# A change to a kernel

A Trainium2 kernel in Tile. Each change is traced through the code before it is run; then its result is given, and at the end why.

## The inputs

From the reference program:

~~~python
D_MODEL = 1024
BATCH = 1
SEQ = 1024
DEPTH = 1
DEC_BATCH = 1
DEC_SEQ = 64
PAST_LEN = 256
CHUNK = 64
N_SB_HEADS = 8
SB_HEAD_DIM = D_MODEL // N_SB_HEADS
D_SB = N_SB_HEADS * SB_HEAD_DIM
SB_BLOCK = 128
N_SG_GROUPS = 4
D_SG = D_MODEL
SG_GROUP_DIM = D_SG // N_SG_GROUPS
SG_CHUNK = 128
N_MEM = 256
N_MEM_HEADS = 4
MEM_HEAD_DIM = D_MODEL // N_MEM_HEADS
D_MEMQ = N_MEM_HEADS * MEM_HEAD_DIM
N_BRANCH = 3
D_FF = -(-8 * D_MODEL // (3 * 256)) * 256
IN_SIZES = (D_SB, D_SB, D_SB, D_SG, D_SG, D_MEMQ)
D_IN = sum(IN_SIZES) + N_BRANCH * D_MODEL
EPS = 1e-6
kernel_name = "stickbreak_gmlp_memory_stream_encoder"
_first_inputs = setup_inputs
_narrow_inputs = setup_inputs
~~~

The reference program's inputs, by name, type and shape:

~~~text
x_prompt: float32 [1, 1024, 1024]
x_sample: float32 [1, 64, 1024]
cache_sb_k: float32 [1, 1, 256, 8, 128]
cache_sb_v: float32 [1, 1, 256, 8, 128]
cache_mem_k: float32 [1, 1, 256, 4, 256]
cache_mem_v: float32 [1, 1, 256, 4, 256]
mem_prompt: float32 [1, 256, 1024]
g_pre_mix: float32 [1, 1024]
w_in: float32 [1, 1024, 9216]
b_gate: float32 [1, 3072]
ln_sg_g: float32 [1, 1024]
ln_sg_b: float32 [1, 1024]
w_spatial: float32 [1, 4, 128, 128]
b_spatial: float32 [1, 4, 128]
g_mem: float32 [1, 1024]
w_mem_kv: float32 [1, 1024, 2048]
w_branch: float32 [1, 3, 1024, 1024]
w_out: float32 [1, 1024, 1024]
g_post_mix: float32 [1, 1024]
g_pre_ffn: float32 [1, 1024]
w_ffn_in: float32 [1, 1024, 5632]
w_ffn_out: float32 [1, 2816, 1024]
g_post_ffn: float32 [1, 1024]
~~~

## The kernel

This version passes the check below. Parts that the changes do not touch are left out, as marked.

~~~python
import math
from contextlib import ExitStack
import concourse.bass as bass
import concourse.tile as tile
from concourse import mybir
from concourse.masks import make_identity
from concourse._compat import with_exitstack
F32 = mybir.dt.float32
F32R = mybir.dt.float32r
AF = mybir.ActivationFunctionType
ALU = mybir.AluOpType
AX = mybir.AxisListType
P = 128
T = 1088
HT = 544
D = 1024
D_FF = 2816
EPS = 1e-6
PAST = 256
# ... lines 20 to 57 left out
class Engine:
    def __init__(self, clocks, name, engine):
        self.clocks, self.name, self.engine = clocks, name, engine
    def __getattr__(self, op):
        fn = getattr(self.engine, op)
        def call(*a, **k):
# ... lines 64 to 66 left out
            if "out" not in k:
                outs.append(rest.pop(0))
# ... lines 69 to 111 left out
    def at(self, *tiles):
        return max([self.wrote.get(x.tensor.name, (0,))[0] for x in tiles], default=0) + self.LATENCY
# ... lines 114 to 124 left out
def encoder_layer(
    ctx: ExitStack,
    tc: tile.TileContext,
    x_prompt, x_sample, cache_sb_k, cache_sb_v, cache_mem_k, cache_mem_v, mem_prompt,
# ... lines 129 to 132 left out
):
    clocks = Clocks()
    clock, at = clocks.t, clocks.at
# ... lines 136 to 139 left out
    arena = ctx.enter_context(tc.tile_pool(name="arena", bufs=1))
# ... lines 141 to 143 left out
    def nm(s):
        cnt[0] += 1
        return f"{s}_{cnt[0]}"
    def A(shape, dt=F32, s="a"):
        return arena.tile(shape, dt, tag="s", name=nm(s), bufs=NSLOT)
    def U(shape, dt=F32, s="u"):
        return arena.tile(shape, dt, tag="u", name=nm(s), bufs=NSMALL)
# ... lines 151 to 162 left out
    def dtile(shape, s):
        return dram.tile(shape, F32, tag=s, name=s)
    def f32(ap):
        return ap.bitcast(F32)
    def f32r(ap):
        return ap.bitcast(F32R)
    def load(dst, src):
        nc.sync.dma_start(dst, src)
    def store(dst, src):
        nc.sync.dma_start(dst, src)
    def act(out, in_, f=AF.Copy, **kw):
        nc.scalar.activation(out, in_, f, **kw)
    def sub(out, a, b):
        nc.vector.tensor_tensor(out, a, b, op=ALU.subtract)
# ... lines 177 to 183 left out
    def split(src, hi, lo):
        n = math.prod(list(src.shape)[1:])
        if src.space == bass.MemoryType.SB and lighter(src, n, DVE_BIAS + 0.07 + 0.00057 * n):
            nc.vector.tensor_copy(hi, src)
        else:
            act(hi, src)
        sub(lo, src, f32(hi))
# ... lines 191 to 198 left out
    make_identity(tc.nc, ident)
    mhalf = keep.tile([P, 1], F32, tag="mhalf", name="mhalf")
    nc.vector.memset(mhalf, -0.5)
    cols = keep.tile([P, 80], F32, tag="cols", name="cols")
    c_gmem, c_gpre, c_gffn, c_lng, c_lnb = [cols[:, 8 * i:8 * i + 8] for i in range(5)]
    c_gate = cols[:, 40:64]
    c_gpm, c_gpf = cols[:, 64:72], cols[:, 72:80]
    vlast = keep.tile([P, 8, 9], F32, tag="vlast", name="vlast")
    ones1 = keep.tile([P, 1], F32, tag="ones1", name="ones1")
    nc.vector.memset(ones1, 1.0)
    memk = [dtile([P, 1024], f"memk{h}") for h in range(4)]
    memv = [dtile([P, 1024], f"memv{h}") for h in range(4)]
    mqT = [[dtile([P, T], f"mqT{r}{p}") for p in "hl"] for r in range(8)]
# ... lines 212 to 218 stand in the diff
    gsc = [dtile([P, T], f"gsc{r}") for r in range(24)]
    osc = [dtile([8, P, T], f"osc{i}") for i in range(3)]
    x2sc = dtile([T, D], "x2sc")
    fS = {n: [dtile([P, 512], f"f{n}_{k}") for k in range(11)] for n in ("A11", "A12", "A22", "S1", "S2", "S3", "S4")}
    sS = [dtile([P, 11, 64], f"sS{h}") for h in range(2)]
    due = []
    streams = []
    BACK = [BACKLOG_MEM]
    def later(n, fn, src=()):
        due.append((max([clock[e] for e in ("pe", "act", "dve")]) + 2.5 * n if n else at(*src), fn))
    def tick(all_=False):
        t = max(clock[e] for e in ("pe", "act", "dve"))
        i = 0
        while i < len(due):
            if all_ or due[i][0] <= t:
                due.pop(i)[1]()
            else:
                i += 1
    def stream(*stages):
        st = list(stages)
        streams.append(st)
        return st
    def background(gen, gap, gate=lambda: True):
        last = [clock["pe"]]
        def do():
            last[0] = clock["pe"]
            try:
                next(gen)
                return True
            except StopIteration:
                return False
        stream(("pe", lambda: last[0] + gap if gate() else None, do))
    def go(st):
        again = st[0][2]()
        if again is not True:
            st.pop(0)
# ... lines 255 to 257 left out
    def ready(t):
        best, now = None, None
        for st in streams:
            eng, need, _, *rank = st[0]
# ... lines 262 to 316 left out
    def get_wop0():
        for _ in range(2):
# ... lines 319 to 321 left out
    def wop(fn, *rs):
        wops.append(fn)
# ... lines 324 to 328 left out
    def run(n):
        for _ in range(n):
            ws, fn = steps[pos[0]]
            pos[0] += 1
            tiles = [get_wop(w) for w in ws]
            fn(tiles)
            for w in ws:
                wop_t.pop(w, None)
    def raw_load(srcs, nk):
        def f():
            r = A([P, nk, 256], F32, "raw")
            w = 256 // len(srcs)
            for i, s in enumerate(srcs):
                load(r[:, :, i * w:(i + 1) * w], s.rearrange("(k p) m -> p k m", p=P))
            return r
        raws.append(f)
# ... lines 345 to 349 left out
    X = {}
    def x_alloc(name, s):
        n = SUBS[s][1]
        X[name, s] = (A([P, 4, n], F32R, f"Xh{name}{s}"), A([P, 4, n], F32R, f"Xl{name}{s}"))
    PCOL = {"a": (224, 512), "b": (512, 768), "ab": (224, 768)}
    TCOL = {"a": (0, 288), "b": (288, 544), "ab": (0, 544)}
    def strassen_unit(halves, consume, phases=("ab",)):
# ... lines 357 to 362 left out
        def mk(name):
            def f():
# ... lines 365 to 367 left out
                if name == "S2":
                    s["S1"], s["S2"] = U([P, 4, P]), U([P, 4, P])
                    add(s["S1"], blk("21"), blk("22"))
                    sub(s["S2"], s["S1"], blk("11"))
                elif name == "S3":
                    s["S3"] = U([P, 4, P])
                    sub(s["S3"], blk("11"), blk("21"))
                elif name == "S4":
                    s["S4"] = U([P, 4, P])
                    sub(s["S4"], blk("12"), s["S2"])
# ... lines 378 to 380 left out
        def products(subs):
# ... lines 382 to 384 left out
            def product(w, xname, post):
                def f(tiles):
                    wt = tiles[0] if tiles else st.pop("w" + w)
# ... lines 388 to 391 left out
                    for s in subs:
                        c0, c1 = PCOL[s]
                        until(lambda: READY.get((xname, s), 0) >= SUBS[s][1])
                        xh, xl = X[xname, s]
                        fill(at(wt, xh, xl))
                        for k in range(4):
                            mm3(pt[:, c0:c1], wt[:, 0, k, :], wt[:, 1, k, :], xh[:, k, :], xl[:, k, :], k == 0, k == 3)
# ... lines 399 to 402 left out
                steps.append(([mk(w)] if subs == phases[0] else [], f))
            def C(m, t):
                return st["c"][m][:, t * HT + lo_:t * HT + hi_]
            def u():
                return U([P, HT])[:, lo_:hi_]
# ... lines 408 to 410 left out
            def p2(pt):
                if "c" not in st:
                    st["c"] = [A([P, T], F32, "c") for _ in range(2)]
# ... lines 414 to 426 left out
            def p4(pt):
                add(C(1, 0), pt, v["U3"])
                v.clear()
                if subs == phases[-1]:
                    consume(st.pop("c"))
# ... lines 432 to 441 left out
    def xchunk(k, t, s):
        xh, xl = X[f"B{k // 4 + 1}{t + 1}", s]
        return xh[:, k % 4, :], xl[:, k % 4, :]
    def conv_pair(parts, xf, halves, evac, post=None, pre=None):
# ... lines 446 to 451 left out
        for m in range(2):
            ws = [mk(i, m) for i in range(len(parts))]
            K = sum(nk for _, nk in parts)
            def f(tiles, m=m, K=K):
                if pre:
                    pre(m)
                for hi, chunks in enumerate(halves):
                    fill(psum_free("b"))
                    pt = PB()
                    for (t, s, out) in chunks:
                        k = 0
                        for i, (_, nk) in enumerate(parts):
# ... lines 464 to 472 left out
                    evac(m, hi, pt)
                    breathe()
                    if post:
                        post(m, hi)
            steps.append((ws, f))
# ... lines 478 to 484 left out
    def segs(i, prompt, sample):
        r = 0
        for t0, n in tile_rows(i):
            a = t0
            while a < t0 + n:
                e = min(t0 + n, 1024) if a < 1024 else t0 + n
                src = prompt[a:e, :] if a < 1024 else sample[a - 1024:e - 1024, :]
                yield src, r, e - a
# ... lines 493 to 496 left out
    def load_tile(i, prompt, sample, s="xt"):
        t = A([P, D], F32, s)[:nrows(i)]
        for src, r, n in segs(i, prompt, sample):
            load(t[r:r + n, :], src)
# ... lines 501 to 527 left out
    def tr4(d):
        src = d["x"]
        n = src.shape[0]
        for h in range(2):
# ... lines 532 to 534 left out
            yield slice(4 * h, 4 * h + 4), pt[:, :, :n]
# ... lines 536 to 548 left out
    READY = {}
    def form_stages(j, get, gcol):
# ... lines 551 to 554 left out
        def put(name, src):
            if (name, s) not in READY:
                x_alloc(name, s)
            hi, lo = X[name, s]
            split(src, hi[:, :, c:c + n], lo[:, :, c:c + n])
            READY[name, s] = READY.get((name, s), 0) + n
# ... lines 561 to 565 left out
        def f0():
            b0 = d["b0"] = (A if n == P else U)([P, 8, n], F32, "bt0")
# ... lines 568 to 570 left out
            else:
                b1 = d["b1"] = U([P, 8, n], F32, "bt1")
# ... lines 573 to 575 left out
        def f1():
            put("B11", d["b0"][:, :4])
            put("B21", d["b0"][:, 4:])
# ... lines 579 to 585 left out
        def f3():
            b11, b21, b12, b22 = v()
            sub(b11, b12, b11)
            t2 = d["t2"] = U([P, 4, n], F32, "t2")
            sub(t2, b22, b11)
            put("T2", t2)
        def f4():
            b11, b21, b12, b22 = v()
            psub(b12, b22, b12)
            sub(b21, b21, d.pop("t2"))
            put("T1", b11)
        def f5():
            b11, b21, b12, b22 = v()
            put("T3", b12)
        def f6():
            b11, b21, b12, b22 = v()
            put("B22", b22)
        def f7():
            put("T4", v()[1])
# ... lines 605 to 607 left out
        return [scale_stage(lambda: get(i0)), ("pe", tile_ready(i0), f0), ("dve", lambda: at(d["b0"]), f1)] + \
            ([scale_stage(lambda: get(2 * j + 1)), ("pe", tile_ready(2 * j + 1), f2)] if j < 4 else []) + \
            [from_b(k + 1, fn) for k, fn in enumerate((f3, f4, f5, f6, f7))]
    MH = {}
    def memkv_pair(h, kv):
        col = kv * D + h * 256
        parts = [([w_mem_kv[0, kh * 512:(kh + 1) * 512, col:col + 256]], 4) for kh in range(2)]
        st = {}
        def evac(m, hi, pt):
            if m == 0:
                st["t"] = U([P, 2, 256], F32, "mkT")
            act(st["t"][:, m, :], pt[:, :256])
            if m == 1:
                stream(("pe", lambda: max(at(st["t"]), psum_free("t")), fin))
        def fin():
# ... lines 623 to 627 left out
            o = U([P, 2, 256], F32, "mko")
            nc.vector.tensor_copy(o, pt)
            dst = mem_v_prompt if kv else mem_k_prompt
            hl = A([P, 2, 2, 256], F32R, "mhl")
            split(o if kv else t, hl[:, 0], hl[:, 1])
            def put():
                store(dst[0, 0, :, h, :].rearrange("(m p) d -> p m d", p=P), o)
                store((memv if kv else memk)[h], f32(hl).rearrange("p s m d -> p (s m d)"))
            later(0, put, (o, hl))
# ... lines 637 to 642 left out
    def win_halves(col):
        return [[w_in[0, kh * 512:(kh + 1) * 512, col:col + 256]] for kh in range(2)]
    def rows_out(dst, f=None):
        def g(p):
            def consume(c):
# ... lines 648 to 650 left out
                for m in range(2):
                    later(0, lambda m=m: store(dst[2 * p + m], c[m]), [c[m]])
            return consume
        return g
    def split_out(dst, c):
        hi = A([P, T], F32R, "rowh")
        act(hi, c)
        sub(c, c, f32(hi))
        later(0, lambda: store(dst[0], f32(hi)), [hi])
        later(0, lambda: store(dst[1], c), [c])
    def q_out(dst):
        def g(p):
            def consume(c):
                for m in range(2):
                    stream(("act", lambda m=m: at(c[m]), lambda m=m: split_out(dst[2 * p + m], c[m])))
            return consume
        return g
    def gates_out(p):
        def consume(c):
# ... lines 670 to 672 left out
            for m in range(2):
                later(0, lambda m=m: store(gsc[2 * p + m], c[m]), [c[m]])
        return consume
    def transposed(c, fin):
        o = A([P, 9, P], F32, "tm")
        def grp(q):
            def g():
                pt = PT()
                blocks = [0, 1, 2, 3] if q == 0 else [4, 5, 6, 7] if q == 1 else [8]
                for i, b in enumerate(blocks):
                    a = b * P if b < 8 else T - P
# ... lines 684 to 689 left out
        stream(*[("pe", lambda: max(at(c), psum_free("t")), grp(q)) for q in range(3)],
               ("sync", lambda: at(o), lambda: fin(o)))
    def tm_store(dst_p, dst_s, h, o):
        store(dst_p[0, 0, :, h, :].rearrange("(j p) d -> p j d", p=P), o[:, :8, :])
        store(dst_s[0, 0, :, h, :], o[64:, 8, :])
    def k_out(p):
        def consume(c):
            for m in range(2):
                h = 2 * p + m
                def fin(o, h=h, m=m):
                    tm_store(sb_k_prompt, sb_k_sample, h, o)
                    split_out(kT[h], c[m])
                transposed(c[m], fin)
        return consume
    def v_out(p):
        def consume(c):
            for m in range(2):
                h = 2 * p + m
                act(vlast[:, h, :8], c[m][:, :1024].rearrange("p (j q) -> p j q", j=8)[:, :, P - 1])
# ... lines 709 to 718 stand in the diff
        def ld():
# ... lines 720 to 733 stand in the diff
            sub(b[64:, 8, :], b[64:, 8, :], a[64:, 8, :])
        def sp():
            a, b = d["a"], d["b"]
            hi = A([P, 8, P], F32R, "vrh")
            act(hi, b[:, :8, :])
            sub(a[:, :8, :], b[:, :8, :], f32(hi))
            later(0, lambda: store(vS[h][0], f32(hi).rearrange("p j d -> p (j d)")), [hi])
            def put():
                store(v8S[h], b[64:, 8, :])
                store(vS[h][1], a[:, :8, :].rearrange("p j d -> p (j d)"))
                VD["stored"] += 1
            later(0, put, [a, b])
            d.clear()
        stream(("sync", lambda: 0 if VD["n"] == h and 1 in O_READY and pos[0] >= VD["at"] + VD_GAP else None, ld),
               ("dve", lambda: 0 if pos[0] >= d["p"] + VD_LAG else None, df), ("act", lambda: at(d["b"]), sp))
    def vg_out(p):
        def consume(c):
            for m in range(2):
                ct = 2 * p + m
                act(c[m], c[m], AF.Gelu_apprx_tanh)
                def fin(o, ct=ct):
                    store(vgS[:8, :, ct * P:(ct + 1) * P].rearrange("t p d -> p t d"), o[:, :8, :])
                    store(vgS[8, :64, ct * P:(ct + 1) * P], o[64:, 8, :])
                transposed(c[m], fin)
        return consume
    COL = {n: i * D for i, n in enumerate(["q", "k", "v", "u", "sv", "mq", "g"])}
# ... lines 760 to 762 left out
            strassen_unit(win_halves(COL[name] + p * 256), mk_(p))
    n_win = len(steps) - n_mem
    BR = [2, 1, 0]
    M = {}
    def load_o(b, t, s, gate=lambda: True):
        o0, n = SUBS[s]
        a = t * HT + o0
        for kh in range(2):
            d = {}
            def ld(kh=kh, d=d):
                r = d["r"] = A([P, 4, n], F32, "oraw")
                load(r, osc[b][kh * 4:kh * 4 + 4, :, a:a + n].rearrange("k p n -> p k n"))
            def sp(kh=kh, d=d):
                name = f"B{kh + 1}{t + 1}"
# ... lines 777 to 783 stand in the diff
        a = t * HT
        for s in "ab":
            o0, n = SUBS[s]
            for k2 in range(4):
                if t == 0:
                    XR[s, k2] = (A([P, 2, 2, n], F32R, "Xrh"), A([P, 2, 2, n], F32R, "Xrl"))
                hi, lo = XR[s, k2]
                for k in range(2):
                    split(M["acc"][2 * k2 + k][:, a + o0:a + o0 + n], hi[:, k, t, :], lo[:, k, t, :])
    def branch_pair(bi, b, p):
        parts = [([w_branch[0, b, kh * 512:(kh + 1) * 512, p * 256:p * 256 + 256]], 4) for kh in range(2)]
        def pre(m):
            g = M["g"] = A([P, T], F32, "grow")
            load(g, gsc[b * 8 + 2 * p + m])
        def evac(m, t, pt):
            c = 2 * p + m
            src = pt[:, 224:768]
            if t == 0 and bi == 0:
                M["acc"][c] = A([P, T], F32, "acc")
# ... lines 803 to 809 left out
        def post(m, t):
            if p == 3 and m == 1:
                if bi < 2:
                    for s in "ab":
                        for st in load_o(BR[bi + 1], t, s):
                            stream(*st)
                else:
                    merged_to_x(t)
        def xf(k, t, s):
            until(lambda: READY.get(("o", b, t, s, k // 4)))
# ... lines 820 to 822 left out
    for bi, b in enumerate(BR):
# ... lines 824 to 826 left out
    def post_stages(i, cols_y, rst, res_load, d, gate):
        n = nrows(i)
        def ld():
            d["x"] = res_load()
            d["y"] = cols_y()
        def tr():
            get_y, _ = d.pop("y")
# ... lines 834 to 840 left out
        return [("sync", lambda: 0 if gate() else None, ld),
# ... lines 842 to 844 left out
    def tile_cols(Y, i, c, pad_n=2):
# ... lines 846 to 849 left out
        pad = U([P, 8, 64], F32, "ypad")
        for q, y in enumerate(Y):
            act(pad[:, q * w:(q + 1) * w, :].rearrange("p m (t n) -> p m t n", t=2), y[:, :, :, a:a + 32])
        return lambda m: pad[:, m, :], [pad]
    def row_stats(tiles, sq, c, R):
        v = {}
        def cols_():
            for i in tiles:
# ... lines 858 to 860 left out
                else:
                    p = U([P, 2, 32], F32, "sqpad")
                    act(p, sq[:, :, a:a + 32])
                    v[i] = p.rearrange("p t n -> p (t n)")
        stream(("act", lambda: at(sq), cols_),
               ("pe", lambda: max(at(*v.values()), psum_free("t")), lambda: R.update(row_rms(tiles, v))))
    def row_rms(tiles, v):
        r = sm.tile([P, 5], F32, tag="rst5", name=nm("rst5"))
        t = PT()
        for n, i in enumerate(tiles):
# ... lines 871 to 877 left out
        return {i: r[:nrows(i), n:n + 1] for n, i in enumerate(tiles)}
    def mix_tail(js, Y, sq, c):
        H, R = {}, {}
        tiles = tiles_of(js)
        row_stats(tiles, sq, c, R)
        done = [0]
        for n, i in enumerate(tiles):
# ... lines 885 to 888 left out
            def keep_x2(i=i, d=d):
                def put(o=d["o"]):
                    r = 0
                    for t0, n in tile_rows(i):
                        store(x2sc[t0:t0 + n], o[r:r + n])
                        r += n
                later(0, put, [d["o"]])
# ... lines 896 to 903 left out
            stream(*st, (e1, n1, sq_))
        for j in js:
            stream(*form_stages(j, lambda i, pop=False: H.pop(i) if pop else H.get(i), c_gffn))
    def out_pair(s, c, n, js, p):
        parts = [([w_out[0, kh * 512:(kh + 1) * 512, p * 256:p * 256 + 256]], 4) for kh in range(2)]
        def evac(m_, hi, pt):
# ... lines 910 to 913 left out
            if m % 2 == 0:
                M["Y"].append(A([P, 2, 2, n], F32, "yT"))
# ... lines 916 to 926 left out
        if n > 128:
            def xf(k, t, s_):
                hi, lo = XR[s, k // 2]
                return hi[:, k % 2, t, c:c + n], lo[:, k % 2, t, c:c + n]
            conv_pair(parts, xf, [[(t, s, cols_of(512 * t, 512 * t + n)) for t in range(2)]], evac)
        else:
            def xf(k, t, s_):
                hi, lo = XR[s, k // 2]
                return hi[:, k % 2, :, c:c + n], lo[:, k % 2, :, c:c + n]
# ... lines 936 to 941 left out
    def forms(f, x):
        k = f % 11
        def put(names):
            for n, src in names:
                store(fS[n][k], src)
                STORED.add((n, k))
        def rows():
            put([("A12", x[:, :512]), ("A22", x[:, 512:1024])] if f >= 11 else [("A11", x[:, :512])])
            store(sS[f // 11][:, k], x[:, 1024:])
            STORED.add(f)
        later(0, rows, [x])
# ... lines 953 to 955 left out
        w, d = ROW.pop("x"), {}
        def s12():
            s = d["s"] = A([P, 2, 512], F32, "fsum")
            add(s[:, 0], w[:, 512:1024], x[:, 512:1024])
            sub(s[:, 1], s[:, 0], w[:, :512])
        def s34():
            s = d["t"] = A([P, 2, 512], F32, "fsum")
            sub(s[:, 0], w[:, :512], w[:, 512:1024])
            sub(s[:, 1], x[:, :512], d["s"][:, 1])
        stream(("dve", lambda: at(x), s12), ("sync", lambda: at(d["s"]), lambda: put([("S1", d["s"][:, 0]), ("S2", d["s"][:, 1])])),
               ("dve", lambda: at(d["s"]), s34),
               ("sync", lambda: at(d["t"]), lambda: put([("S3", d["t"][:, 0]), ("S4", d["t"][:, 1])])))
    def ffn_in_unit(f, phases):
        ca, cb = f * P, D_FF + f * P
        halves = [[w_ffn_in[0, kh * 512:(kh + 1) * 512, ca:ca + P], w_ffn_in[0, kh * 512:(kh + 1) * 512, cb:cb + P]]
                  for kh in range(2)]
# ... lines 972 to 982 left out
    def fout_sample_load(p1):
        small = A([P, 2, 3, 2, 64], F32R, "fs")
        for h in range(2):
            d = {}
            def lds(h=h, d=d):
                d["r"] = A([P, NK, 64], F32, "fsr")
                load(d["r"], sS[h])
            def sps(h=h, d=d):
                q = FO["s", h] = (A([P, 8, 2, 64], F32R, "fs"), small[:, h])
                for i, (a, n) in enumerate(((0, 8), (8, 3))):
                    split(d["r"][:, a:a + n], q[i][:, :n, 0], q[i][:, :n, 1])
                d.clear()
            stream(("sync", lambda h=h: 0 if pos[0] >= p1 + FS_GATE[h] and
                    all(f in STORED for f in range(h * NK, h * NK + NK)) else None, lds),
                   ("act", lambda d=d: at(d["r"]), sps))
    def fout_begin():
        sel = FO["sel"] = U([P, 2, 64], F32, "sel")
        for i in range(2):
            add(sel[:, i], ident[:, :64], ident[:, 64:])
    def w_raw(h, m, k):
        def f():
            if (h, k) not in FO:
                FO[h, k] = A([P, 2, 512], F32, "fw")
            load(FO[h, k][:, m], w_ffn_out[0, (h * NK + k) * P:(h * NK + k + 1) * P, m * 512:(m + 1) * 512])
            return FO[h, k][:, m]
        raws.append(f)
        return len(raws) - 1
    def a_raw(name, k):
        def f():
            until(lambda: (name, k) in STORED)
            x = U([P, 512], F32, "fa")
            load(x, fS[name][k])
            return x
        raws.append(f)
        return len(raws) - 1
    def fsplit(src, between=lambda: None):
# ... lines 1019 to 1021 left out
        sub(t[:, 1], src, f32(t[:, 0]))
# ... lines 1023 to 1027 left out
    def w_sum(name, k):
        t, b = FO[0, k], FO[1, k]
        if name == "p5":
            sub(t[:, 1], t[:, 1], t[:, 0])
        elif name == "p6":
            sub(b[:, 1], b[:, 1], t[:, 1])
        elif name == "p7":
            sub(t[:, 0], b[:, 1], t[:, 0])
        else:
            sub(b[:, 0], b[:, 0], b[:, 1])
    SUMS = {}
    for k in range(NK):
        for n, name in ((NK + 2 * k + 1, "p5"), (3 * NK + k, "p6"), (3 * NK + 6 + k, "p7"), (4 * NK + 6 + k, "p4")):
            SUMS.setdefault(n, []).append((name, k))
# ... lines 1042 to 1054 left out
    SAMPLE = {"p1": (0, True, True), "p2": (1, True, True), "p3": (1, True, False), "p5": (0, False, True)}
# ... lines 1056 to 1059 left out
    def fout_sample(name, w, k):
        h, first, last = SAMPLE[name]
# ... lines 1062 to 1064 left out
        for i in range(2):
            nc.tensor.matmul(FO["e"], lhsT=s, rhs=w[:, i], start=first and k == 0 and i == 0,
                             stop=last and k == NK - 1 and i == 1)
        if k == NK - 1 and last:
            e = FO.pop("e")
            if name == "p1":
                FO["y2"] = U([P, 512], F32, "ys")
                act(FO["y2"], e)
            elif name == "p2":
                FO["y1"] = U([P, 512], F32, "ys")
# ... lines 1075 to 1078 left out
    def sample_out():
        def do():
            y = [FO.pop("y1"), FO.pop("y2")]
# ... lines 1082 to 1090 left out
        stream(("pe", lambda: max(at(FO["y1"], FO["y2"]), psum_free("b")), do))
    SQ, RES = {}, {}
    def square(j, m, src):
        n = src.shape[0]
        ss = sm.tile([P, 1], F32, tag="ssf", name=nm("ssf"), bufs=18)[:n]
        act(U([P, 512], F32, "junk")[:n], src, AF.Square, accum_out=ss)
        SQ.setdefault(j, {})[m] = (ss, src)
        if len(SQ[j]) == 2:
# ... lines 1099 to 1102 left out
            def ld():
                x = RES[j] = A([P, D], F32, "x2r")[:n_]
                load(x, x2sc[j * P:j * P + n_])
            def put(m):
                src = SQ[j][m][1]
                x = RES[j][:, m * 512:(m + 1) * 512]
                nc.vector.scalar_tensor_tensor(x, src, SQ[j]["r"], x, op0=ALU.mult, op1=ALU.add)
            def out(m):
                x = RES[j][:, m * 512:(m + 1) * 512]
                store(y_prompt[0][j * P:(j + 1) * P, m * 512:(m + 1) * 512] if j < 8 else
                      y_sample[0][:, m * 512:(m + 1) * 512], x)
            need = ("dve", lambda: max(at(RES[j], SQ[j]["r"]), at(SQ[j][0][1], SQ[j][1][1])))
            st = [x for m in range(2) for x in ((*need, lambda m=m: put(m)),
                                                ("sync", lambda: at(RES[j]), lambda m=m: out(m)))]
            if j in RES:
                stream(*st)
            else:
                stream(("sync", lambda: 0, ld), *st)
    def res_early(j):
        x = RES[j] = A([P, D], F32, "x2r")
        load(x, x2sc[j * P:j * P + P])
    def pair(pt):
        return pt.rearrange("p (i n) -> p i n", i=2)
    def scaled(j0, m, c, make=None):
        g = FO["g"][:, m * 512:(m + 1) * 512]
        for i in range(2):
# ... lines 1129 to 1132 left out
            stream(*st)
    def fout_post(name, jp, pt):
# ... lines 1135 to 1137 left out
        src = pair(pt)
# ... lines 1139 to 1146 left out
        elif name == "p6":
            t, c = FO["p1", jp], FO.pop(("p3", jp))
            add(t, src, t)
            scaled(2 * jp, 0, FO.pop(("C11", jp)))
            scaled(2 * jp, 1, c, lambda i: add(c[:, i], c[:, i], t[:, i]))
        elif name == "p7":
            t, c = FO["p1", jp], FO.pop(("p5", jp))
# ... lines 1154 to 1160 left out
    def fout_step(name, k):
        ws = fout_ops(name, k)
        def f(tiles):
            w, a = tiles
            if name == "p6" and k == 0:
                FO["g"] = A([P, D], F32, "gpf")
                load(FO["g"], g_post_ffn.to_broadcast([P, D]))
# ... lines 1168 to 1180 left out
        steps.append((ws, f))
    def fout_last():
        kept = []
        def first(k, ws):
            def f(tiles):
# ... lines 1186 to 1188 left out
                if k >= LAST_K:
                    kept.append((w, a))
# ... lines 1191 to 1198 left out
            steps.append((ws, f))
        def rest(j):
            def f(tiles):
                pt = FO["pt", j // 2]
                for k, (w, a) in enumerate(kept):
# ... lines 1204 to 1206 left out
            steps.append(([], f))
        for k in range(NK):
            first(k, fout_ops("p4", k))
        for j in range(4):
            steps.append(([], lambda tiles, j=j: res_early(4 + j)))
# ... lines 1212 to 1219 left out
    def cross_load(h):
# ... lines 1221 to 1223 left out
        s["q"] = [(A([P, T], F32, "mqh"), A([P, T], F32, "mql")) for _ in range(2)]
        load(cc[:, 0], cache_mem_k[0, 0, :, h, :].rearrange("(m p) d -> p m d", p=P))
        load(s["k"].rearrange("p s m d -> p (s m d)"), memk[h])
        for dt in range(2):
            for i in range(2):
                load(s["q"][dt][i], mqT[2 * h + dt][i])
        load(s["v"].rearrange("p s m d -> p (s m d)"), memv[h])
        load(cc[:, 1], cache_mem_v[0, 0, :, h, :].rearrange("(m p) d -> p m d", p=P))
        s["q"] = [(f32r(a), f32r(b)) for a, b in s["q"]]
        s["k"], s["v"] = f32r(s["k"]), f32r(s["v"])
    def cross_prep(h):
        s = CR[h]
        t = PT().rearrange("p (d m) -> p d m", d=2)
        for dt in range(2):
            for m in range(2):
# ... lines 1239 to 1245 stand in the diff
        es, pts, sums = {}, {}, {}
        def sc(h, g):
            s = CR[h]
            nt = 4 if g < 2 else 1
            kk = s["k"] if g < 2 else s["c"]
            z = (PB() if g < 2 else PT())[:, :nt * 256].rearrange("p (t m) -> p t m", t=nt)
            for ti in range(nt):
                a = (g * 4 + ti) * P if g < 2 else T - P
                for dt in range(2):
                    qh, ql = s["q"][dt]
                    mm3(z[:, ti, :], qh[:, a:a + P], ql[:, a:a + P], kk[:, 0, dt, :], kk[:, 1, dt, :], dt == 0, dt == 1)
            mx = sm.tile([P, 4], F32, tag="mx", name=nm("mx"))
            sume = sm.tile([P, 4], F32, tag="sume", name=nm("sume"))
            e = A([P, 4, 256], F32, "e")
            nc.vector.tensor_reduce(mx[:, :nt], z, axis=AX.X, op=ALU.max)
# ... lines 1261 to 1265 left out
        def nrm(h, g):
            nt = 4 if g < 2 else 1
            e, sume = es[h, g], sums.pop((h, g))
# ... lines 1269 to 1271 left out
        def trp(h, g):
            e = es.pop((h, g))
            if g < 2:
# ... lines 1275 to 1278 left out
                hi, lo = A([P, 2, 512], F32R, "pth"), A([P, 2, 512], F32R, "ptl")
                split(t, hi, lo)
                pts[h, g] = (hi, lo)
            else:
                t = PT()[:, :256].rearrange("p (m q) -> p m q", m=2)
                for m in range(2):
                    tp(t[:, m, :], e[:, 0, m * P:(m + 1) * P])
                f = A([P, 2, P], F32, "ptf")
                act(f, t)
                pts[h, g] = f
        def pv(h, g):
            s = CR[h]
            v, cc = s["v"], s["cc"]
            if g < 2:
                hi, lo = pts.pop((h, g))
                av = PB().rearrange("p (d q) -> p d q", d=2)
                for dt in range(2):
# ... lines 1296 to 1303 stand in the diff
                for dt in range(2):
# ... lines 1305 to 1321 stand in the diff
        for n in range(len(items) + 3):
            if n < len(items):
                h, g = items[n]
                sc(h, g)
                if g == 0 and 0 < h < 3:
                    cross_load(h + 1)
                if g == 1 and h + 1 < 4:
                    prep = (cross_prep(i) for i in [h + 1])
                yield
            if 0 <= n - 1 < len(items):
                nrm(*items[n - 1])
            if 0 <= n - 2 < len(items):
                trp(*items[n - 2])
                yield
            next(prep, None)
            if 0 <= n - 3 < len(items):
                pv(*items[n - 3])
                yield
            next(prep, None)
    SG = {}
    def sg_setup():
        wsr = U([P, 4, P], F32, "wsr")
        wT = SG["wT"] = U([P, 4, P], F32, "wsT")
        bsp = U([P, 4, P], F32, "bsp")
        load(wsr, w_spatial[0].rearrange("g t s -> t g s"))
        load(bsp.rearrange("p g t -> p (g t)"), b_spatial.rearrange("o g t -> o (g t)").to_broadcast([P, 512]))
# ... lines 1348 to 1352 left out
        for _ in range(3):
            yield
# ... lines 1355 to 1358 left out
        for _ in range(2):
            yield
# ... lines 1361 to 1363 left out
        for ct in range(8):
# ... lines 1365 to 1367 left out
            if ct % 2:
                yield
    def sg_norm():
        done = [0]
        for i in range(9):
            n = P if i < 8 else 64
            d = {}
            def ld(i=i, n=n, d=d):
                v = d["v"] = A([P, D], F32, "vt")[:n]
                load(v, vgS[i][:n])
# ... lines 1378 to 1388 left out
            def put(i=i, n=n, d=d):
                store(vgS[i][:n], d["v"])
                done[0] += 1
                if i < 8:
                    d.clear()
            def ld2(d=d, n=n):
                d["g"], d["b"] = A([P, D], F32, "lng")[:n], A([P, D], F32, "lnb")[:n]
                load(d["g"], ln_sg_g.to_broadcast([n, D]))
                load(d["b"], ln_sg_b.to_broadcast([n, D]))
# ... lines 1398 to 1400 left out
            def put2(d=d):
                store(sg_v_sample[0, 0], d["g"])
                d.clear()
            st = [("sync", lambda i=i: 0 if i < done[0] + 1 else None, ld), ("dve", lambda d=d: at(d["v"]), stats),
                  ("dve", lambda d=d: at(d["r"]), norm), ("sync", lambda d=d: at(d["v"]), put)]
            if i == 8:
                st += [("sync", lambda: 0, ld2), ("dve", lambda d=d: at(d["g"], d["b"]), affine),
                       ("sync", lambda d=d: at(d["g"]), put2)]
            stream(*st)
    def sg_spatial():
        done = [0]
        for ct in range(8):
# ... lines 1413 to 1415 left out
            def ld(ct=ct, sl=sl, d=d):
                v, u = d["v"], d["u"] = A([P, 9, P], F32, "vct"), A([P, T], F32, "urow")
                load(v[:, :8, :], vgS[:8, :, sl].rearrange("t p d -> p t d"))
                load(v[:64, 8, :], vgS[8, :64, sl])
                load(u, uT[ct])
            def mix(ct=ct, g=g, d=d):
# ... lines 1422 to 1427 left out
                o = d["v"] = A([P, T], F32, "sgo")
# ... lines 1429 to 1434 left out
            def gate(d=d):
                mul(d["v"], d["v"], d["u"])
            def put(ct=ct, d=d):
                store(osc[1][ct], d["v"])
                d.clear()
                done[0] += 1
                if ct == 7:
                    SG.clear()
                    O_READY[1] = 0
            stream(("sync", lambda ct=ct: 0 if ct < done[0] + 2 and "bias" in SG else None, ld),
                   ("pe", lambda d=d: max(at(d["v"], SG["bias"]), psum_free("b"), psum_free("t")), mix),
                   ("dve", lambda d=d: at(d["u"], d["v"]), gate), ("sync", lambda d=d: at(d["v"]), put))
    SB = {}
    def sb_load(h):
        assert VD["stored"] > h
        s = SB[h] = {}
        for n, src, w in (("k", kT, T), ("q", qT, T), ("vv", vS, 1024)):
            pair = []
            for i in range(2):
                t = A([P, w], F32, n)
                load(t, src[h][i])
                pair.append(f32r(t))
            s[n] = pair
# ... lines 1458 to 1468 stand in the diff
        s["v8"] = x[:, 640:]
        nc.gpsimd.memset(x[:64, 640:], 0.0)
        load(x[64:, 640:], v8S[h])
    def sb_prep(h):
        s = SB[h]
# ... lines 1474 to 1480 stand in the diff
            nc.gpsimd.tensor_copy(ks[:, i, 256:], f32(s["k"][i][:, 1024:]))
        s["prep"] = True
    BATCH = [[(0, 0), (2, 128), (1, 512)], [(3, 0), (8, 512)], [(4, 0)], [(5, 0)], [(6, 0)], [(7, 0)]]
    def length(i):
        return 320 if i == 8 else (i + 1) * P
    def sb_masks():
        masks = {}
        m = A([P, 1024], F32, "mask")
        nc.gpsimd.memset(m, 1.0)
        nc.gpsimd.affine_select(out=m, in_=m, pattern=[[1, 1024]], base=-895,
                                channel_multiplier=-1, compare_op=ALU.is_gt, fill=0.0)
        for b, batch in enumerate(BATCH):
            if len(batch) == 1:
                masks[b] = m[:, 1024 - length(batch[0][0]):]
            else:
                t = A([P, sum(length(i) for i, _ in batch)], F32, "maskb")
# ... lines 1497 to 1500 left out
    def sb_all():
# ... lines 1502 to 1504 left out
        def z(h, b):
# ... lines 1506 to 1509 left out
            L = sum(length(i) for i, _ in BATCH[b])
            for i, c in BATCH[b]:
                kh, kl = s["k"] if i < 8 else (s["ks"][:, 0, :], s["ks"][:, 1, :])
                Li = length(i)
                qa = i * P if i < 8 else T - P
# ... lines 1515 to 1519 left out
                for q in range(parts):
                    o = base + c + q * w
                    mm3(pt[:, o:o + wm], qh[:, qa:qa + P], ql[:, qa:qa + P], kh[:, q * w:q * w + wm],
# ... lines 1523 to 1525 left out
        def scan(h, b):
            pr = As[h, b]
            L = sum(length(i) for i, _ in BATCH[b])
            nc.vector.tensor_tensor_scan(pr[:, :L][:, ::-1], pr[:, :L][:, ::-1], masks[b][:, ::-1], 1.0,
                                         op0=ALU.mult, op1=ALU.max)
        def trp(h, b):
            a = As.pop((h, b))
# ... lines 1533 to 1535 left out
            for i, c in BATCH[b]:
                offs = [o * P for o in range(i + 1)] if i < 8 else [0, 128, 192]
                for j, o in enumerate(offs):
                    tp(t[:, j0 + j, :], a[:, c + o:c + o + P])
                nb = len(offs)
                segs_.append((i, j0, nb))
                j0 += nb
            parts = []
            for i, j0, nb in segs_:
                if i == 8:
                    f = U([P, 3, P], F32, "ats")
# ... lines 1547 to 1550 left out
                if (h, g) not in ATs:
                    ATs[h, g] = [(A([P, 4, 256], F32R, "ath"), A([P, 4, 256], F32R, "atl"))
                                 for _ in range(1 if g < 2 else 2)]
# ... lines 1554 to 1557 left out
                for q in range((nb + 3) // 4):
                    n = min(4, nb - 4 * q)
                    hi, lo = ATs[h, g][q]
                    parts.append((t[:, j0 + 4 * q:j0 + 4 * q + n, :], hi[:, :n, o:o + P], lo[:, :n, o:o + P]))
            for src, hi, lo in parts:
                act(hi, src)
            for src, hi, lo in parts:
                sub(lo, src, f32(hi))
        def av(h, g):
            s = SB[h]
            pt = PT()
            if h not in osb:
                osb[h] = A([P, T], F32, "osb")
            if g == 8:
                f = ATs.pop((h, 8))
# ... lines 1573 to 1578 left out
            at = ATs.pop((h, g))
            nb = 2 * g + 2
            for j in range(nb):
                hi, lo = at[j // 4]
                mm3(pt[:, :256], vh[:, j, :], vl[:, j, :], hi[:, j % 4, :], lo[:, j % 4, :], j == 0, j == nb - 1)
# ... lines 1584 to 1586 left out
            if g == 3:
                o = osb.pop(h)
                del SB[h]
                def put():
                    store(osc[0][h], o)
                    if h == 7:
                        O_READY[0] = 0
                later(0, put, [o])
# ... lines 1595 to 1599 left out
        for n in range(N + SB_LAG + 1):
            at_item[0] = n
            if n < N:
# ... lines 1603 to 1608 left out
                if b == 1 and h == 7:
                    for i, (t, s) in enumerate(CHUNKS):
                        for st in load_o(BR[0], t, s, lambda i=i: at_item[0] >= O_FIRST + i * O_GAP):
                            stream(*st)
                if n == N - 1:
                    SB["z_done"] = True
                yield
            if 0 <= n - SB_LAG < N:
                trp(*items[n - SB_LAG])
                yield
# ... lines 1619 to 1621 left out
            if 0 <= n - SB_LAG - 1 < N:
                h, b = items[n - SB_LAG - 1]
                for g in AFTER.get(b, []):
                    av(h, g)
                    yield
    mt = []
    for j in range(2):
        xt = A([P, D], F32, "mt")
        load(xt, mem_prompt[0, j * P:(j + 1) * P, :])
        mt.append(xt)
    vecs = U([80, P], F32, "vecs")
    r = 0
    for v, n in ((g_mem, 8), (g_pre_mix, 8), (g_pre_ffn, 8), (ln_sg_g, 8), (ln_sg_b, 8), (b_gate, 24),
                 (g_post_mix, 8), (g_post_ffn, 8)):
        load(vecs[r:r + n, :], v.rearrange("o (r p) -> (o r) p", p=P))
        r += n
    get_wop0()
    MH["h"] = [A([P, 4, 256], F32R, "memh") for _ in range(2)]
    MH["l"] = [A([P, 4, 256], F32R, "meml") for _ in range(2)]
    for j in range(2):
        d = {}
        def fm(j=j, d=d):
# ... lines 1644 to 1649 left out
            READY["mem"] = READY.get("mem", 0) + 1
        stream(rms_stage(lambda j=j: mt[j], d), scale_stage(lambda d=d: d if "r" in d else None),
               ("pe", lambda d=d: max(at(d["x"]), psum_free("t")) if "cols" in READY else None, fm))
# ... lines 1653 to 1656 left out
    READY["cols"] = True
    until(lambda: READY.get("mem") == 2)
    mt.clear()
    H, N = {}, {}
    for n, i in enumerate([0, 1, 2, 3, 8, 4, 5, 6, 7]):
        def ld(i=i):
            H[i] = load_tile(i, x_prompt[0], x_sample[0])
        d = {}
        e1, n1, a = rms_stage(lambda i=i: H[i], d)
        def sq_(a=a, i=i, d=d):
            a()
            del H[i]
            N[i] = d
        stream(("sync", lambda n=n: 0 if len(H) + len(N) < X_AHEAD else None, ld), (e1, n1, sq_))
    for j in (0, 1, 4, 2, 3):
        stream(*form_stages(j, lambda i, pop=False: N.pop(i) if pop else N.get(i), c_gpre))
    RA[0] = 2
    LA[0] = LA_MEM
    run(n_mem)
    LA[0] = LA_FIRST
    run(7)
    LA[0] = LA_WIN
# ... lines 1679 to 1686 stand in the diff
    for h in range(8):
        v_diff(h)
    run(n_win - 7 * 25 - CR_EARLY)
    p0 = pos[0]
    stream(("sync", lambda: 0 if pos[0] > p0 else None, lambda: cross_load(0)),
           ("sync", lambda: 0 if pos[0] > p0 + CR_NEXT else None, lambda: cross_load(1)),
           ("pe", lambda: max(at(CR[0]["cc"]), psum_free("t")), lambda: cross_prep(0)))
    run(7 + CR_EARLY)
    BACK[0] = BACKLOG_ATT
    def other():
        sb_load(0)
        for _ in range(4):
            yield
        sb_prep(0)
        yield
        yield from sb_all()
    ot = other()
    until(lambda: 1 in CR and "c" in CR[0])
    for n, _ in enumerate(cross_all()):
# ... lines 1706 to 1711 left out
    background(ot, SB_GAP)
    BACK[0] = BACKLOG
    LA[0] = LA_BR
    run(n_branch)
    M["acc"].clear()
    READY.clear()
    LA[0] = LA_OUT
    BACK[0] = BACKLOG_OUT
    run(n_out)
    XR.clear()
    LA[0] = LA_F1
    run(7 * len(FIRST))
    LA[0] = LA_FIN
    run(n_fin - 7 * len(FIRST) - 7)
# ... lines 1726 to 1728 left out
    run(7)
# ... lines 1730 to 1732 left out
    run(n_fout)
    drain()
_INS = ['x_prompt', 'x_sample', 'cache_sb_k', 'cache_sb_v', 'cache_mem_k', 'cache_mem_v', 'mem_prompt',
# ... lines 1736 to 1742 left out
def kernel(**inputs):
# ... lines 1744 to 1750 left out
    for name in _INS:
        a = _np.ascontiguousarray(inputs[name])
        arrays[f"in_{name}_dram"] = a
        args.append(nc.dram_tensor(f"in_{name}_dram", a.shape, _mybir.dt.from_np(a.dtype), kind="ExternalInput").ap())
    for i, (shape, dtype) in enumerate(_OUTS):
        dt = _mybir.dt.from_np(_np.dtype(dtype))
        args.append(nc.dram_tensor(f"out_{i}_dram", shape, dt, kind="ExternalOutput").ap())
# ... lines 1758 to 1761 left out
~~~

## The check

Each version is built for the chip and then run in the instruction-level simulator with its race detector on. The run must end, and the outputs must be finite and agree with the reference within bounds. A version can fail by a data race, a semaphore race, a deadlock, NaN or inf, wrong values, a read of memory that it has not written, or a refusal by the build. The simulator fills memory that was never written with NaN and refuses most reads of bytes that still belong to an earlier tile. Tile gives a tile its slot at its first write; tiles of one tag take their slots in the order in which the code first writes them, while other ready work may be reordered; a deadlock over slots is found when the kernel is built.

## Change 1, to the kernel above

~~~diff
--- before.py
+++ after.py
@@ -212,7 +212,10 @@
     qT = [[dtile([P, T], f"qT{r}{p}") for p in "hl"] for r in range(8)]
     kT = [[dtile([P, T], f"kT{r}{p}") for p in "hl"] for r in range(8)]
     vS = [[dtile([P, 1024], f"vS{r}{p}") for p in "hl"] for r in range(8)]
-    vtS = [dtile([T, P], f"vtS{r}") for r in range(8)]
+    vtS = [dtile([1025, P], f"vtS{r}") for r in range(8)]
+    vsS = dtile([8, 321, P], "vsS")
+    vcS = [dtile([P, 256], f"vcS{r}") for r in range(8)]
+    osm = [dtile([8, P, T], f"osm{p}") for p in "hl"]
     v8S = [dtile([64, P], f"v8S{r}") for r in range(8)]
     uT = [dtile([P, T], f"uT{r}") for r in range(8)]
     vgS = dtile([9, P, D], "vgS")
@@ -709,10 +712,21 @@
                 act(vlast[:, h, 8:], c[m][:, T - 1:])
                 def fin(o, h=h):
                     tm_store(sb_v_prompt, sb_v_sample, h, o)
-                    store(vtS[h][:1024].rearrange("(j p) d -> p j d", p=P), o[:, :8, :])
-                    store(vtS[h][1024:], o[64:, 8, :])
+                    store(vtS[h][1:].rearrange("(j p) d -> p j d", p=P), o[:, :8, :])
+                    store(vsS[h, 257:], o[64:, 8, :])
                 transposed(c[m], fin)
         return consume
+    def cache_diffs():
+        for h in range(8):
+            x = U([P, 2, 2, P], F32, "vc")
+            for r in range(2):
+                load(x[:, r], vsS[h, r:r + 256].rearrange("(m p) d -> p m d", p=P))
+            for _ in range(2):
+                yield
+            sub(x[:, 0], x[:, 0], x[:, 1])
+            yield
+            store(vcS[h], x[:, 0].rearrange("p m d -> p (m d)"))
+            yield
     VD = {"at": 0, "n": 0, "stored": 0}
     def v_diff(h):
         d = {}
@@ -720,14 +734,9 @@
             VD["at"] = d["p"] = pos[0]
             VD["n"] += 1
             a, b = d["a"], d["b"] = A([P, 9, P], F32, "vta"), A([P, 9, P], F32, "vtb")
-            t = vtS[h]
-            load(a[:, :8, :], t[:1024].rearrange("(j p) d -> p j d", p=P))
-            load(a[64:, 8, :], t[1024:])
-            nc.gpsimd.memset(b[:1, 0, :], 0.0)
-            load(b[1:, 0, :], t[:P - 1])
-            load(b[:, 1:8, :], t[P - 1:8 * P - 1].rearrange("(j p) d -> p j d", p=P))
-            load(b[64:65, 8, :], cache_sb_v[0, 0, PAST - 1:, h, :])
-            load(b[65:, 8, :], t[1024:T - 1])
+            for x, r in ((a, 1), (b, 0)):
+                load(x[:, :8, :], vtS[h][r:r + 1024].rearrange("(j p) d -> p j d", p=P))
+                load(x[64:, 8, :], vsS[h, 256 + r:320 + r])
         def df():
             a, b = d["a"], d["b"]
             sub(b[:, :8, :], b[:, :8, :], a[:, :8, :])
@@ -777,7 +786,18 @@
                 x_alloc(name, s)
                 split(d.pop("r"), *X[name, s])
                 READY["o", b, t, s, kh] = True
-            yield [("sync", lambda: 0 if b in O_READY and gate() else None, ld), ("act", lambda d=d: at(d["r"]), sp)]
+            def ld2(kh=kh):
+                pair = []
+                for i in range(2):
+                    x = A([P, 4, n], F32, "Xo")
+                    load(x, osm[i][kh * 4:kh * 4 + 4, :, a:a + n].rearrange("k p n -> p k n"))
+                    pair.append(f32r(x))
+                X[f"B{kh + 1}{t + 1}", s] = pair
+                READY["o", b, t, s, kh] = True
+            if b == 2:
+                yield [("sync", lambda: 0 if b in O_READY and gate() else None, ld2)]
+            else:
+                yield [("sync", lambda: 0 if b in O_READY and gate() else None, ld), ("act", lambda d=d: at(d["r"]), sp)]
     O_READY = {}
     XR = {}
     def merged_to_x(t):
@@ -1239,7 +1259,6 @@
                 tp(t[:, dt, m * P:(m + 1) * P], s["cc"][:, 0, m, dt * P:(dt + 1) * P])
         s["c"] = A([P, 2, 2, 256], F32R, "chl")
         split(t, s["c"][:, 0], s["c"][:, 1])
-        s["o"] = [A([P, T], F32, "mosb") for _ in range(2)]
         s["left"] = 3
     def cross_all():
         scale = 256 ** -0.5
@@ -1296,8 +1315,8 @@
                     sl = slice(dt * P, (dt + 1) * P)
                     for m in range(2):
                         mm3(av[:, dt, :], v[:, 0, m, sl], v[:, 1, m, sl], hi[:, m, :], lo[:, m, :], m == 0, m == 1)
-                for dt in range(2):
-                    act(s["o"][dt][:, g * 512:(g + 1) * 512], av[:, dt, :])
+                hi, lo = A([P, 2, 512], F32R, "mosh"), A([P, 2, 512], F32, "mosl")
+                c0, n = g * 512, 512
             else:
                 f = pts.pop((h, g))
                 av = PT()[:, :256].rearrange("p (d q) -> p d q", d=2)
@@ -1305,17 +1324,19 @@
                     for m in range(2):
                         nc.tensor.matmul(av[:, dt, :], lhsT=cc[:, 1, m, dt * P:(dt + 1) * P], rhs=f[:, m, :],
                                          start=m == 0, stop=m == 1)
-                for dt in range(2):
-                    act(s["o"][dt][:, 1024:], av[:, dt, 64:])
+                hi, lo = U([P, 2, 64], F32R, "mosh"), U([P, 2, 64], F32, "mosl")
+                av, c0, n = av[:, :, 64:], 1024, 64
+            act(hi, av)
+            sub(lo, av, f32(hi))
             s["left"] -= 1
-            if s["left"] == 0:
-                o = s["o"]
-                def put():
-                    for dt in range(2):
-                        store(osc[2][2 * h + dt], o[dt])
-                    if h == 3:
-                        O_READY[2] = 0
-                later(0, put, o)
+            last = s["left"] == 0
+            def put():
+                for i, x in enumerate((f32(hi), lo)):
+                    store(osm[i][2 * h:2 * h + 2, :, c0:c0 + n].rearrange("r p n -> p r n"), x)
+                if last and h == 3:
+                    O_READY[2] = 0
+            later(0, put, [hi, lo])
+            if last:
                 del CR[h]
         items = [(h, g) for h in range(4) for g in range(3)]
         prep = iter(())
@@ -1458,11 +1479,7 @@
             if n == "k":
                 c = s["c"] = U([P, 4, P], F32, "sbc")
                 load(c[:, :2], cache_sb_k[0, 0, :, h, :].rearrange("(m p) d -> p m d", p=P))
-        load(c[:, 2:], cache_sb_v[0, 0, :, h, :].rearrange("(m p) d -> p m d", p=P))
-        b = s["cb"] = U([P, 2, P], F32, "sbb")
-        nc.gpsimd.memset(b[:1, 0, :], 0.0)
-        load(b[1:, 0, :], cache_sb_v[0, 0, :P - 1, h, :])
-        load(b[:, 1, :], cache_sb_v[0, 0, P - 1:2 * P - 1, h, :])
+        load(c[:, 2:].rearrange("p m d -> p (m d)"), vcS[h])
         s["vv"] = [t.rearrange("p (j d) -> p j d", j=8) for t in s["vv"]]
         x = A([P, 768], F32, "ksv")
         s["ks"] = f32r(x[:, :640]).rearrange("p (s m) -> p s m", s=2)
@@ -1474,7 +1491,6 @@
         t = PT()
         for m in range(2):
             tp(t[:, m * P:(m + 1) * P], s["c"][:, m, :])
-        sub(s["c"][:, 2:], s.pop("cb"), s["c"][:, 2:])
         ks = s["ks"]
         split(t[:, :256], ks[:, 0, :256], ks[:, 1, :256])
         for i in range(2):
@@ -1679,8 +1695,16 @@
     RA[0] = 3
     BACK[0] = BACKLOG
     run(7 * 7)
+    zero = U([8, P], F32, "zero")
+    nc.gpsimd.memset(zero, 0.0)
+    store(vsS[:, 0], zero)
+    store(vsS[:, 1:257].rearrange("h s d -> s h d"), cache_sb_v[0, 0])
+    for h in range(8):
+        store(vtS[h][:1], zero[h:h + 1])
     sg_norm()
-    run(7 * 12)
+    run(7 * 8)
+    background(cache_diffs(), 2)
+    run(7 * 4)
     background(sg_setup(), 2)
     run(7 * 4)
     sg_spatial()
~~~

### Trace

1. Hunks in the diff's order.
 - DRAM: `vtS` becomes [1025, P]. New are `vsS` [8, 321, P], `vcS` 8×[P, 256] and `osm` 2×[8, P, T].
 - `v_out.fin`: prompt rows go to `vtS[h][1:]`, sample rows to `vsS[h, 257:]`.
 - `cache_diffs`: a generator with one "u" tile per head, two loads, a subtract and a store.
 - `v_diff.ld`: four loads replace six loads and a memset.
 - `load_o`: for b == 2, two direct loads per half ("s" tag) replace load plus split.
 - `cross_prep`: `s["o"]` is removed.
 - `cross_all.pv`: hi/lo tiles per group and a store to `osm` per group.
 - `sb_load`, `sb_prep`: the shifted cache and its subtract are removed, and `vcS[h]` is loaded.
 - Main: zero rows and a cache copy are written, then `background(cache_diffs(), 2)`.

2. Shifted prompt rows. `vtS[h][1:]` is 1024 rows, so row 1+j holds v[j], and `store(vtS[h][:1], zero[h:h + 1])` gives row 0. In `ld`, a takes r = 1, rows 1..1024 = v[0..1023]. b takes r = 0, rows 0..1023 = 0, v[0], .., v[1022]. Block j = 7 of b is rows 896..1023. The old b had zero in row 0 and t[:P-1] next, so the values agree.

3. Shifted sample rows. `vsS[h]` has row 0 zero, rows 1..256 the cache, rows 257..320 the sample. a reads `256 + r : 320 + r` = 257..320, 64 rows into partitions 64..127. b reads 256..319: cache row 255, then sample 0..62. The old code loaded `PAST - 1` into partition 64 and `t[1024:T - 1]` after it, which is the same. The top index 321 equals the dimension.

4. Cache differences. `load(x[:, r], vsS[h, r:r + 256]...)`: r = 0 gives 0, cache 0..254; r = 1 gives cache 0..255. `sub(x[:, 0], x[:, 0], x[:, 1])` is shifted minus plain. The removed `sub(s["c"][:, 2:], s.pop("cb"), s["c"][:, 2:])` was also shifted minus plain. The layout "p (m d)" is written and read alike: `vcS[h]` is [P, 256] and `c[:, 2:]` is [P, 2, 128]. The subtract has two SBUF inputs starting at partition 0, so the quadrants match.

5. Are those rows written before `cache_diffs` reads them? It reads rows 0..256 of `vsS`. Both stores stand before `background(...)` in the main body, and the generator body runs only when stepped. Row 256 and row 0 come from `vsS[:, 1:257]` and `vsS[:, 0]`. Rows 257.. are not read there. Tile orders the DRAM write and the later read, with semaphores for completion, as the Trainium skill's DMA page demands for a DMA that reads what another wrote.

6. The writes themselves. `cache_sb_v[0, 0]` indexes as [s, h, d] = [256, 8, 128], as `cache_sb_v[0, 0, :P - 1, h, :]` shows. The destination rearranged to "s h d" has the same shape with 128 contiguous elements last. This is DRAM to DRAM on the SP queue, with no cast and no transpose. It makes 2048 runs, far below the descriptor limit. `zero` is [8, P], memset on GpSimd in SBUF; a DMA may start at partition h. The clock wrapper's handling of a transfer without SBUF is in left-out lines.

7. Is `vcS[h]` complete when `sb_load(h)` loads it? Only `VD["stored"] > h` is asserted. The generator takes four yields per head, so 33 steppings including the last, each due after a PE gap of 2. By the branch order the window pairs are 6×4 + 12 = 36, thus 252 steps. It is started after 7 + 49 + 56 = 112 steps, and `sb_load(0)` comes after all of `n_win`. About 140 steps remain, each with 8 `mm3` over 288 or 256 columns. Even one full-rate pass per product costs about 0.9 microseconds a step, and three passes more. 66 units against several hundred leave wide margin. Also every `v_diff` waits for `1 in O_READY`, set only after `sg_spatial`, which is started later than this generator. The scheduling of `streams` is partly unseen, yet nothing printed holds this stream back.

8. v_diff's other side: are `vsS[h, 257:]` and `vtS[h][1:]` written first? `fin` does both, right after the same `tm_store`; the gate of `ld` through O_READY[1] is unchanged. Row 0 is stored before any `v_diff(h)` is called.

9. The "u" slots. `x` is 2·2·128·4 = 2048 B; `U([P, HT])` is already 2176 B, so the slot does not grow. x stays alive over three yields. Could a later "u" tile wait for x while x's subtract stands behind it? The subtract and the store open no new slot in that tag, so they may be scheduled past the waiting first write; the loads that feed the subtract are traced before the waiter. There is no cycle. `zero` is released after its nine stores, all traced at once.

10. Cross attention, g < 2. `hi, lo` from `pts` feed the matmuls, then are rebound to new "s" tiles of 2·512·4 = 4096 B, below `[P, T]` at 4352 B. `act(hi, av)` reads PSUM and writes SBUF. `sub(lo, av, f32(hi))` has one PSUM tensor input and one SBUF, within the skill's limit of one PSUM input for VectorE. ACT and DVE read the same banks; Tile serializes same-bank pairs of two engines, so no collision. For g == 2 the view `av[:, :, 64:]` is [P, 2, 64], matching the "u" tiles, c0 = 1024, n = 64. The old code took `av[:, dt, 64:]` into columns 1024.. too.

11. `put` stores to `osm[i][2h:2h + 2, :, c0:c0 + n]` as "p r n", source [P, 2, n], so r = dt and the row is 2h + dt as before. Columns 0..511, 512..1023 and 1024..1087 cover T. Closures: `hi, lo, c0, n, last` are locals of each `pv` call, so no late binding.

12. Is O_READY[2] possibly set before an earlier group's store is traced? `later(0, ...)` dates each entry by `at(hi, lo)`. Each hi is written on ACT and each lo on DVE, in item order, with clocks that advance, so dates do not fall. `tick` scans `due` in insertion order, and an earlier entry is due whenever a later one is. The entry for (3, 2) therefore runs last, and all 12 groups are stored before `ld2` is allowed.

13. `ld2` reads `osm[i][kh*4:kh*4 + 4, :, a:a + n]`, the region `osc[2]` had. `X[...] = pair` gives two [P, 4, n] views; `xchunk` unpacks two and takes `[:, k % 4, :]`, which fits. Lo is stored as F32 and viewed as F32R after a load; `split_out` with `sb_load` handles q the same way, with `c` F32 and `f32r(t)`. The remainder is written unrounded by the subtract, as in `split_out`. READY is set once the loads are traced, and Tile orders matmul after load.

14. Does replacing X entries hurt a pending reader? All window steps are run before `cross_all` begins, and `load_o(BR[0])` is called from `sb_all` after that. Later `load_o` for b = 1, 0 uses the old path with `x_alloc`. Slots held drop from three per half to two. `osc[2]` is left unused, but no printed reader remains.

15. Weighing. Indices, shapes, dtypes and operand rules hold throughout. The riskiest new access is the load of `vcS[h]` in `sb_load`, ordered in the trace only by the background's pace; it is closed by `background(cache_diffs(), 2)` standing 140 steps ahead. Residual doubt lies in unseen wrapper lines and slot counts. The forecast is a pass.

Verdict before the run: it passes the check (chance of passing: 85 in 100).

### Result

The version passed the check.

## Why change 1 passed

A near version deadlocked:

~~~text
DeadlockException: Deadlock detected!
Tile u_756_5439 (needed by I-5441, InstTensorTensor from kernel.py::64) is waiting for a slot of tag 'u' of pool 'arena' (bufs=11); all of that tag's slots are held by u_755_5438, vc_731_5293, vc_732_5295, vc_737_5317, vc_738_5319, vc_740_5335, vc_741_5337, vc_744_5355, vc_745_5357, vc_749_5390, vc_750_5392.
If the tiles on a line above must be live at the same time, raise bufs= for their tag or give some of them another tag.
  line 1783, in kernel: with _tile.TileContext(nc) as tc:
~~~

From that version to this one:

~~~diff
--- before.py
+++ after.py
@@ -717,14 +717,15 @@
                 transposed(c[m], fin)
         return consume
-    def cache_diff(h):
-        d = {}
-        def ld():
+    def cache_diffs():
+        for h in range(8):
+            x = U([P, 2, 2, P], F32, "vc")
             for r in range(2):
-                x = d[r] = U([P, 2, P], F32, "vc")
-                load(x, vsS[h, r:r + 256].rearrange("(m p) d -> p m d", p=P))
-        def df():
-            sub(d[0], d[0], d[1])
-        stream(("sync", lambda: 0, ld), ("dve", lambda: at(d[0], d[1]) + 2, df),
-               ("sync", lambda: at(d[0]), lambda: store(vcS[h], d[0].rearrange("p m d -> p (m d)"))))
+                load(x[:, r], vsS[h, r:r + 256].rearrange("(m p) d -> p m d", p=P))
+            for _ in range(2):
+                yield
+            sub(x[:, 0], x[:, 0], x[:, 1])
+            yield
+            store(vcS[h], x[:, 0].rearrange("p m d -> p (m d)"))
+            yield
     VD = {"at": 0, "n": 0, "stored": 0}
     def v_diff(h):
@@ -1702,8 +1703,6 @@
         store(vtS[h][:1], zero[h:h + 1])
     sg_norm()
-    run(7 * 7)
-    for h in range(8):
-        run(1 if h < 7 else 0)
-        cache_diff(h)
+    run(7 * 8)
+    background(cache_diffs(), 2)
     run(7 * 4)
     background(sg_setup(), 2)
~~~

The place most easily broken is the shared tag "u", with 11 slots. The near version's `cache_diff(h)` opened two "vc" tiles per head, `x = d[r] = U([P, 2, P], F32, "vc")`. It started a head after each `run(1 if h < 7 else 0)`, and no head waited for the one before. Eight heads ask for 16 tiles. The message shows ten "vc" tiles and `u_755_5438` holding all 11 slots while the TensorTensor I-5441 needs one for `u_756_5439`, likely the second tile of `s["S1"], s["S2"] = U([P, 4, P]), U([P, 4, P])`: both carry the default name `u`, their numbers are adjacent, and I-5441 would be the `sub` into `S2`.

Here one generator serves all heads. `x = U([P, 2, 2, P], F32, "vc")` is one tile, and the next head's tile is opened only after this head's `sub`, its `store(vcS[h], ...)` and a yield have been traced. So at most one "vc" tile has uses still untraced, where the near version had ten held. Eight are opened in all. The tile's 2048 bytes stay under the 2176 of `U([P, HT])`.

That a tile waits while all slots of its tag are held, and that such a deadlock is found at the build, comes from the message and the stated check; that a tile is released only after all its accesses is how Tile works. Why the near version's subtracts could not run past the waiter is not printed.

On a chip. No chip run of this version is shown, and a pass in the simulator leaves that open.

The trace in hindsight. The outcome was reached, but the slot risk was closed by a weak reason. Step 9 is the deciding place. Its "they may be scheduled past the waiting first write" does not suffice as a safeguard: the near version's subtract and store open no "u" slot either, yet it deadlocked. The true protection is one tile per head, opened after the previous store. Step 15 named the `vcS[h]` load as riskiest; the near run points to the "u" slots. The counts 33, 112, 252, 140, 2048 and 2176 hold. Step 7 leaned on partly unseen stream scheduling, step 6 on the unseen clock wrapper; the pass settles both in the simulator, along with the doubt about slot counts.

To carry over. When new background work takes tiles from a tag shared with the main computation, count how many it can hold before their last uses are traced, against that tag's `bufs`. That a tile's remaining uses need no new slot did not prevent the deadlock here.
